# A change to a kernel

A Trainium2 kernel in Tile. Each change is traced through the code before it is run; then its result is given, and at the end why.

## The inputs

From the reference program:

~~~python
D_MODEL = 1024
BATCH = 1
SEQ = 256
DEPTH = 1
GRID_W = 64
CTX_LEN = 256
MIX_WIDTH = D_MODEL // 2
HEAD_DIM = 64
GQA_HEADS = MIX_WIDTH // HEAD_DIM
GQA_KV_HEADS = GQA_HEADS // 4
NA_HEADS = MIX_WIDTH // HEAD_DIM
NA_WIN_ROWS = 8
NA_WIN_COLS = 16
FOURIER_WIDTH = MIX_WIDTH
FOURIER_GROUPS = 4
FOURIER_GROUP_DIM = FOURIER_WIDTH // FOURIER_GROUPS
CONV_WIDTH = MIX_WIDTH
CONV_KERNEL = 31
N_BRANCHES = 4
N_EXPERTS = 16
N_EXPERT_GROUPS = 4
EXPERTS_PER_GROUP = N_EXPERTS // N_EXPERT_GROUPS
TOP_K = 2
EXPERT_FF = D_MODEL // 2
Q_BLOCK = 128
ROPE_THETA = 10000.0
EPS = 1e-6
ATTN_SCALE = HEAD_DIM ** -0.5
GQA_Q_WIDTH = GQA_HEADS * HEAD_DIM
GQA_KV_WIDTH = GQA_KV_HEADS * HEAD_DIM
NA_WIDTH = NA_HEADS * HEAD_DIM
PROJ_SIZES = (GQA_Q_WIDTH, GQA_KV_WIDTH, GQA_KV_WIDTH, NA_WIDTH, NA_WIDTH, NA_WIDTH,
              FOURIER_WIDTH, 2 * CONV_WIDTH, N_BRANCHES * D_MODEL)
PROJ_SPLITS = tuple(int(v) for v in np.cumsum(PROJ_SIZES)[:-1])
DEPTH_2 = 2
AAA_LORA = 64
def setup_inputs(seed=0):
    out = dict(first_inputs(seed))
    for name, value in second_inputs(seed + 1).items():
        if name != "x":
            out[name + "_2"] = value
    return out
def setup_inputs(seed=0):
    import zlib
    import numpy as np
    out = dict(_drawn_inputs(seed))
    spreads = {}
    factors = {'norm1_g': 4.086,
     'q_norm_g': 4.741,
     'k_norm_g': 8.0,
     'na_rpb': 8.0,
     'conv_b': 4.76,
     'conv_norm_g': 6.525,
     'ada_b_2': 3.993,
     'rw_w1_2': 8.0,
     'rw_w2_2': 8.0,
     'rw_a0_2': 5.172,
     'rw_a1_2': 5.127,
     'rw_a2_2': 4.966,
     'rw_kk_2': 8.0,
     'rw_ka_2': 8.0,
     'rw_gn_g_2': 7.905,
     'rw_gn_b_2': 6.078,
     'kv_ada_w_2': 7.07,
     'kv_ada_b_2': 8.0,
     'kv_knorm_2': 33.1,
     'fx_qnorm_2': 33.011,
     'moe_bgrp_2': 7.682,
     'moe_bexp_2': 5.97}
    for name, (base, spread) in spreads.items():
        noise = np.random.default_rng([zlib.crc32(name.encode()), seed]).standard_normal(out[name].shape)
        drawn = base * np.exp(spread * noise) if base else spread * noise
        out[name] = __import__('jax').numpy.asarray(drawn.astype(out[name].dtype))
    for name, factor in factors.items():
        out[name] = (out[name] * factor).astype(out[name].dtype)
    return out
~~~

## The kernel

This version passes the check below. Parts that the changes do not touch are left out, as marked.

~~~python
import itertools
import math
from contextlib import ExitStack, contextmanager
import numpy as np
import concourse.bass as bass
import concourse.tile as tile
from concourse import mybir
from concourse._compat import with_exitstack
FT = mybir.dt.float32
FR = mybir.dt.float32r
I32 = mybir.dt.int32
AF = mybir.ActivationFunctionType
OP = mybir.AluOpType
AX = mybir.AxisListType
ET = mybir.EngineType
NEG = -1.0e30
EM5 = math.exp(-0.5)
ALPHA = 4 ** 0.25
RING = 3
LIVE, EVERY, PROJ, FILL, TAIL = 3, 5, 2, 4, 3
PARTS = ((0, 4), (4, 6))
FILL_1 = 12
GROUP = 4
SIDE_TAPS, LATE = 2, 1
BATCH1, STATIC1 = 64, 2
BATCH2, STATIC2 = 32, 2
MORE = {"mixer": 1, "moe1": 3, "moe2a": 3, "moe2b": 3}
HALVES = {"mixer": 2, "fox": 2}
SIZES = (64, 128, 256, 512, 1024, 2048)
POOLS = {"mixer": (9, 4, 5, 7, 13, 3), "moe1": (12, 4, 9, 4, 8, 4), "rwkv": (7, 19, 14, 14, 6, 7),
         "moe2a": (12, 4, 8, 3, 11, 3), "fox": (12, 4, 10, 18, 9, 4), "moe2b": (12, 4, 8, 3, 11, 3)}
WIN_COLS = [(0, 512), (512, 768), (768, 1280), (1280, 1792), (1792, 2304), (2304, 2816),
            (2816, 3328), (3328, 3840)] + [(3840 + 512 * i, 4352 + 512 * i) for i in range(8)]
def tile_keys():
    keys = [("mod", i) for i in range(12)] + [("win", i) for i in range(16)] + [("nab",)]
    keys += [("wb", n) for n in range(4)] + [("wo", i) for i in range(2)]
    keys += [("m1", e, i) for e in range(16) for i in range(3)]
    keys += [("ada", l, i) for l in range(2) for i in range(12)] + [("kva", i) for i in range(4)]
    keys += [("kr", i) for i in range(4)] + [("v", i) for i in range(4)]
    keys += [("lora1",), ("lora2",), ("lora3",)]
    keys += [("rwo", i) for i in range(2)] + [("kvw", i) for i in range(4)]
    keys += [("wqg", i) for i in range(4)] + [("fwo", i) for i in range(2)]
    keys += [("m2", l, e, i) for l in range(2) for e in range(32) for i in range(3)]
    return keys
KEYS = tile_keys()
INDEX = {k: i for i, k in enumerate(KEYS)}
def rows(w, k):
    n = w.shape[-1]
    return np.ascontiguousarray(w.reshape(k, 128, n).transpose(1, 0, 2)).reshape(128, k * n)
def gate_up(g, u, n):
    s = np.stack([g.reshape(4, 128, n, 512 // n), u.reshape(4, 128, n, 512 // n)], axis=3)
    return s.transpose(1, 0, 2, 3, 4).reshape(128, 4096)
def na_bias(rpb):
    t = np.arange(256)
    r, c = t // 64, t % 64
    st = np.clip(c - 8, 0, 48)
    dr = r[None, :] - r[:, None] + 7
    dc = c[None, :] - c[:, None] + 15
    ok = (c[None, :] >= st[:, None]) & (c[None, :] < st[:, None] + 16)
    b = rpb[:, dr, np.clip(dc, 0, 30)]
    b = np.where(ok[None], b, np.float32(NEG))
    return b.reshape(8, 2, 128, 256).transpose(2, 0, 1, 3).reshape(128, 4096)
# ... lines 63 to 120 left out
def col(v):
    v = np.asarray(v)
    return v.reshape(-1, 128).T
PF_ITEMS = [("c", 8), ("c_ctx", 8), ("c_2", 8), ("b_mod", 48), ("norm1_g", 8), ("norm2_g", 8),
# ... lines 125 to 131 left out
PF_N = _n
def pack_features(a):
    parts = []
    for k, w in PF_ITEMS:
# ... lines 136 to 140 left out
        elif k in ("kn", "qn"):
            v = np.tile((a["kv_knorm_2"] if k == "kn" else a["fx_qnorm_2"][0]).reshape(64, 1), (2, 1))
# ... lines 143 to 153 left out
PB_ITEMS = [("q_norm_g", 64), ("k_norm_g", 64), ("router_bias", 16), ("rb0", 36), ("rb1", 36),
# ... lines 155 to 159 left out
PB_N = _n
PR_ITEMS = ["final", "lng0", "lnb0", "lng1", "lnb1", "lng2", "lnb2",
# ... lines 162 to 180 left out
CS_AT = {}
# ... lines 182 to 186 left out
    def add(name, v, which=0):
        n = sum(x.shape[1] for x in sets[which])
        v = np.asarray(v, np.float64).reshape(128, -1).astype(np.float32)
        CS_AT[name] = (which, n, n + v.shape[1])
        sets[which].append(v)
# ... lines 192 to 227 left out
CST, CSR, DFT = constants()
class Kernel:
    def __init__(self, ctx, tc, io):
        self.tc, self.nc, self.io = tc, tc.nc, io
        nc = self.nc
        pool = lambda name, bufs, **k: ctx.enter_context(tc.tile_pool(name=name, bufs=bufs, **k))
# ... lines 234 to 237 left out
        self.cst = self.p1.tile([128, CST.shape[1]], FT, name="cst")
        self.pf = self.p1.tile([128, PF_N], FT, name="pf")
        self.pb = self.p1.tile([128, PB_N], FT, name="pb")
# ... lines 241 to 243 left out
        self.x = self.p1.tile([128, 2, 1024], FT, name="x")
        nc.scalar.dma_start(self.x, io["x"].rearrange("(t p) d -> p t d", p=128))
        self.ident = self.c("ident")
        self.rc = self.p1.tile([128, 16], FT, name="rc")
        self.par = 0
        self.xT = []
        self.pools, self.folds, self.line, self.raw, self.ready = {}, [], [], [], []
# ... lines 251 to 253 left out
    def work(self, phase):
        with ExitStack() as st:
            for size, n in zip(SIZES, POOLS[phase]):
                self.pools[size] = st.enter_context(self.tc.tile_pool(name=f"{phase}{size}", bufs=n))
            self.n_more = MORE.get(phase, 0)
            if self.n_more:
                self.more = st.enter_context(self.tc.tile_pool(name=f"{phase}ring", bufs=self.n_more))
            self.turn, self.halves = 0, phase in HALVES
            self.n_raw = HALVES.get(phase, 0)
            if self.n_raw:
                self.raws = st.enter_context(self.tc.tile_pool(name=f"{phase}raw", bufs=self.n_raw))
# ... lines 265 to 267 left out
    def c(self, name):
        i, a, b = CS_AT[name]
        return (self.csr if i else self.cst)[:, a:b]
    def f(self, name):
        a, b = PF_AT[name]
        return self.pf[:, a:b]
    def b(self, name):
        a, b = PB_AT[name]
        return self.pb[:, a:b]
    def t(self, n, dt=FT):
        size = min(v for v in SIZES if v >= n)
        x = self.pools[size].tile([128, size], dt, name=f"w{size}", tag="w")
        return x[:, :n]
    def bank(self):
        return self.pp.tile([128, 512], FT, name="bank", tag="bank")
    def mm(self, out, lhsT, rhs, start=True, stop=True, **k):
        self.nc.tensor.matmul(out, lhsT, rhs, start=start, stop=stop, **k)
    def tr(self, out, x):
        self.nc.tensor.transpose(out, x, self.ident)
    def copy(self, out, x, eng=None):
        if eng is None:
            self.par ^= 1
            eng = "vs"[self.par]
        if eng == "v":
            self.nc.vector.tensor_copy(out, x)
        elif eng == "s":
            self.nc.scalar.activation(out, x, AF.Copy)
        else:
            self.nc.gpsimd.tensor_copy(out, x)
    def ring(self, half=False, dt=FT):
        if half or not self.more:
            pool = self.pr
        elif self.halves and (self.line or self.raw or self.ready):
            pool = self.more
        else:
            pool = self.pr if self.turn < RING else self.more
            self.turn = (self.turn + 1) % (RING + self.n_more)
        return pool.tile([128, 4096], dt, name="wt", tag="wt")
    def w(self, *key):
        x = self.ring()
        n = 4096
        if key[0] == "win":
            n = 8 * (WIN_COLS[key[1]][1] - WIN_COLS[key[1]][0])
        else:
            n = {"lora1": 2304, "lora2": 2048, "lora3": 2048, "v": 2048}.get(key[0], 4096)
        self.nc.sync.dma_start(x[:, :n], self.io["w"][INDEX[key]][:, :n])
        return x[:, :n]
    def parts(self, out, x, sub=None):
        self.copy(out[0], x, "s")
        (sub or self.nc.vector).tensor_sub(out[1], x, out[0])
    def stream(self, *keys):
        for key in keys:
            self.line += [(key, i) for i in range(1 if key == ("win", 1) else 2)]
    def ahead(self):
        while self.line and len(self.raw) < self.n_raw:
            key, i = self.line.pop(0)
            h = self.raws.tile([128, 2048], FT, name="raw", tag="raw")
            self.nc.sync.dma_start(h, self.io["w"][INDEX[key]][:, 2048 * i:2048 * i + 2048])
            self.raw.append((key, h))
    def split_ready(self, n=3, sub=None):
        while len(self.ready) < n and self.raw:
            key, h = self.raw.pop(0)
            x = self.ring(True, FR)
            parts = [x[:, :2048], x[:, 2048:]]
            self.parts(parts, h, sub)
            self.ready.append((key, parts))
            self.ahead()
    def half(self, key):
        self.split_ready()
        k, parts = self.ready.pop(0)
        assert k == key
        return parts
    def mm3(self, out, x, w, start, stop):
        self.mm(out, x[0], w[0], start, False)
        self.mm(out, x[0], w[1], False, False)
        self.mm(out, x[1], w[0], False, stop)
    def dense3(self, key, h, width, out, side=None, nk=8):
        banks = [self.bank()[:, :width] for _ in h]
        n = 2048 // width
        for k0 in range(0, nk, n):
# ... lines 348 to 352 left out
            while self.later:
                self.later.pop(0)()
            if side:
                side()
        for c, p in enumerate(banks):
            out(c, p)
    def affine(self, out, x, a, b, eng=None):
        if eng is None:
            self.par ^= 1
            eng = "vs"[self.par]
        if eng == "v":
            self.nc.vector.tensor_scalar(out, x, a, b, op0=OP.mult, op1=OP.add)
        else:
            self.nc.scalar.activation(out, x, AF.Identity, bias=b, scale=a)
    def scaled(self, out, x, a, eng):
        if eng == "v":
            self.nc.vector.tensor_scalar(out, x, a, None, op0=OP.mult)
        else:
            self.nc.scalar.activation(out, x, AF.Copy, scale=a)
    def sqrt_next(self):
        self.nc.scalar.activation(self.t(1), self.c("eps")[:, 0:1], AF.Sqrt)
    def rsqrt(self, ss, n, eps):
        self.nc.scalar.activation(ss, ss, AF.Sqrt, bias=self.c("eps")[:, eps:eps + 1], scale=1.0 / n)
        self.nc.vector.reciprocal(ss, ss)
    def columns(self, names, x, at):
        self.nc.gpsimd.memset(x, 0.0)
        for i, n in enumerate(names):
            self.nc.scalar.activation(x[:, :, at + i], self.f(n), AF.Silu)
        return x
    def matvec(self, key, cs, p, first):
        if self.next_fill and self.next_fill[0] == key:
            t = self.next_fill[1]
        else:
            t = self.w(*key)
        self.next_fill = None
        t = t.rearrange("p (k n) -> p k n", k=8)
        for i in range(2):
            for j in range(4):
                kk = 4 * i + j
                self.mm(p[32 * j:32 * j + 32], cs[:, kk, :], t[:, kk, :], first and i == 0, i == 1,
                        skip_group_check=True)
    def folded(self, p, n, out, bias):
        m = self.t(512)
        self.copy(m, p, "s" if self.line else "v")
        def fold():
            q = self.bank()
            for b in range(4):
                self.mm(q[:, GROUP * b:GROUP * b + n], m[:, 128 * b:128 * b + 128], self.c("fold")[:, :n])
            q = q[:, :4 * GROUP].rearrange("p (b v) -> p v b", v=GROUP)
            self.nc.vector.tensor_add(out.rearrange("p (v b) -> p v b", b=4), q[:, :n],
                                      bias.rearrange("p (v b) -> p v b", b=4))
        self.folds.append(fold)
    def both(self, p, at):
        m = self.t(512)
        self.copy(m, p, "v")
        def fold():
            q = self.bank()
            for b in range(4):
                self.mm(q[:, 2 * b:2 * b + 2], m[:, 128 * b:128 * b + 128], self.c("fold")[:, :2])
            for v, out in enumerate((self.modx, self.modc)):
                self.nc.vector.tensor_add(out[:, at:at + 4], q[:, v:8:2], self.f("b_mod")[:, at:at + 4])
        self.folds.append(fold)
    def flush(self, group=True):
        if group and self.group:
            p, n, out, bias, at = self.group
            self.group = None
            self.folded(p, n, out[:, at:at + 4 * n], bias[:, at:at + 4 * n])
        while self.folds:
            self.folds.pop()()
    def fill(self, key, cs, out, bias, at):
        self.flush(False)
        if not self.group:
            self.group = [self.bank(), 0, out, bias, at]
        v = self.group[1]
        self.matvec(key, cs[:, :, GROUP - 1 - v:GROUP + 31 - v], self.group[0], v == 0)
        self.group[1] += 1
        if v == GROUP - 1:
            p, n, out, bias, at = self.group
            self.group = None
            self.folded(p, n, out[:, at:at + 4 * n], bias[:, at:at + 4 * n])
    def fill_ahead(self, upto):
        if self.n_fills - len(self.fills) < upto and self.fills and not self.next_fill:
            key = self.fills[0][0]
            self.next_fill = (key, self.w(*key))
    def setup_mods(self):
        n = GROUP + 31
        cs1, cs2 = (self.columns([v], self.p1.tile([128, 8, n], FT, name=v), GROUP - 1) for v in ("c", "c_2"))
        self.modx = self.p1.tile([128, 48], FT, name="modx")
        self.modc = self.p1.tile([128, 16], FT, name="modc")
        self.ada = self.p1.tile([128, 96], FT, name="ada")
        self.kva = self.p1.tile([128, 16], FT, name="kva")
# ... lines 444 to 450 left out
    def filler(self, upto=36):
        if self.n_fills - len(self.fills) < upto and self.fills:
            self.fill(*self.fills.pop(0))
            return True
    def need(self, upto):
        while self.n_fills - len(self.fills) < upto:
            self.fill(*self.fills.pop(0))
            if self.halves:
                self.fill_ahead(upto)
        self.flush()
    def spread(self, out, v, plus=0.0, by=1.0):
        for h in range(2):
            p = self.bank()
            for kk in range(4):
                self.mm(p[:, 128 * kk:128 * kk + 128],
                        v[:, 4 * h + kk:4 * h + kk + 1].to_broadcast([128, 128]), self.ident)
            if by == 1.0:
                self.nc.scalar.activation(out[:, 512 * h:512 * h + 512], p, AF.Identity,
                                          bias=self.c("eps")[:, 3:4] if plus else 0.0)
            else:
                self.nc.vector.tensor_scalar(out[:, 512 * h:512 * h + 512], p, plus, by, op0=OP.add, op1=OP.mult)
    def row(self, name, queue=None):
        x = self.t(1024)
        i = PR_ITEMS.index(name)
        (queue or self.nc.gpsimd).dma_start(x, self.io["pr"][i:i + 1].to_broadcast([128, 1024]))
        return x
# ... lines 477 to 489 left out
    def features(self, x):
        y = [self.t(1024, FR), self.t(1024, FR)]
        for i, p in enumerate(self.transposed(x)):
            self.parts([v[:, 512 * i:512 * i + 512] for v in y], p)
        return [v.rearrange("p (k n) -> p k n", k=8) for v in y]
    def transposed(self, x):
        banks = [self.bank(), self.bank()]
        for kk in range(8):
            self.tr(banks[kk // 4][:, 128 * (kk % 4):128 * (kk % 4) + 128], x[:, 128 * kk:128 * kk + 128])
        return banks
    def features_of(self, banks, a, b):
        y = [self.t(1024, FR), self.t(1024, FR)]
        for i in range(2):
            v = self.t(512)
            for j in range(4):
                kk = 4 * i + j
                self.affine(v[:, 128 * j:128 * j + 128], banks[i][:, 128 * j:128 * j + 128],
                            a[:, kk:kk + 1], b[:, kk:kk + 1], "sv"[i])
            self.parts([h[:, 512 * i:512 * i + 512] for h in y], v)
        return [v.rearrange("p (k n) -> p k n", k=8) for v in y]
    def rms(self, x, scratch):
        ss = self.t(1)
        self.nc.scalar.activation(scratch, x, AF.Square, accum_out=ss)
        self.rsqrt(ss, 1024, 0)
        return ss
    def stats(self):
        return self.t(12).rearrange("p (c n) -> p c n", c=2)
    def norm_of(self, st):
        nc = self.nc
        ag = self.t(nc.vector.BN_AGGR_DIM)
        nc.vector.bn_aggr(ag, st)
        r = self.t(1)
        nc.scalar.activation(r, ag[:, 1:2], AF.Sqrt, bias=self.c("eps")[:, 1:2])
        nc.vector.reciprocal(r, r)
        return ag[:, 0:1], r
    def normalise(self, x, st):
        mean, r = self.norm_of(st)
        self.nc.vector.tensor_scalar(x, x, mean, r, op0=OP.subtract, op1=OP.mult)
        self.xT.append(self.transposed(x))
    def fold_in(self, scale, shift, g, b=None):
        nc = self.nc
        nc.gpsimd.tensor_scalar(scale, scale, 1.0, None, op0=OP.add)
        if b is not None:
            t = self.t(8)
            nc.gpsimd.tensor_mul(t, scale, b)
            nc.gpsimd.tensor_add(shift, shift, t)
        nc.gpsimd.tensor_mul(scale, scale, g)
    def ln(self, i):
        v = self.f("ln")[:, 16 * i:16 * i + 16]
        return v[:, :8], v[:, 8:]
    def fold_router(self, w, n, A, B, out, plus=None):
        w = w.rearrange("p (k n) -> p k n", k=8)
        p = self.bank()
        for kk in range(8):
            self.mm(p[:, :n], B[:, kk:kk + 1].to_broadcast([128, 128]), w[:, kk, :], kk == 0, kk == 7)
        if plus is None:
            self.nc.vector.tensor_copy(out, p[:, :n])
        else:
            self.nc.vector.tensor_add(out, plus, p[:, :n])
        self.nc.gpsimd.tensor_mul(w, w, A[:, :, None].to_broadcast([128, 8, n]))
    def fold_moe2(self, l):
        a = self.ada[:, 48 * l:48 * l + 48]
        self.fold_in(a[:, 32:40], a[:, 24:32], *self.ln(2 * l))
        rb = self.b(f"rb{l}")
        self.fold_router(self.f("r2")[:, 288 * l:288 * l + 288], 36, a[:, 32:40], a[:, 24:32], rb, rb)
    def restore(self, x, out, g, b=None, by=None):
        nc = self.nc
        def row(name):
            v = self.row(name, nc.scalar)
            if by:
                nc.gpsimd.tensor_scalar(v, v, by, None, op0=OP.mult)
            return v
# ... lines 562 to 570 left out
    def dense(self, key, hT, width, out, tts=(0, 1), nk=8):
        t = self.w(*key).rearrange("p (k n) -> p k n", k=nk)
        for tt in tts:
            p = self.bank()
            for kk in range(nk):
                self.mm(p[:, :width], hT[:, kk, 128 * tt:128 * tt + 128], t[:, kk, :width],
                        kk == 0, kk == nk - 1)
            out(tt, p[:, :width])
    def head_ss(self, p, n, out):
        sq = self.t(n * 64)
        self.nc.scalar.activation(sq, p, AF.Square)
        self.nc.vector.reduce_sum(out, sq.rearrange("p (h d) -> p h d", d=64), axis=AX.X)
# ... lines 583 to 615 left out
    def attention_unit(self, qT, kT, j, v_at, yT, bias=None):
        nc = self.nc
        P = {}
# ... lines 619 to 637 left out
        PT = {}
# ... lines 639 to 654 left out
    def mixer(self, x):
# ... lines 656 to 661 left out
        def normed(src):
            tiles = []
            for tt in range(2):
                xn = self.t(1024)
                r = self.rms(src[tt], xn)
                nc.vector.tensor_scalar(xn, src[tt], r, None, op0=OP.mult)
                tiles.append(xn)
            return tiles
# ... lines 670 to 687 left out
        A = self.t(16)
# ... lines 689 to 701 left out
        def turned(k, out, scale=None):
            q = self.bank()
            for j in range(4):
                self.tr(q[:, 128 * j:128 * j + 128], k[:, 128 * j:128 * j + 128])
            q = q.rearrange("p (j n) -> p j n", j=4)
            if scale is None:
                self.copy(out, q)
            else:
                nc.scalar.activation(out, q, AF.Copy, scale=scale)
        def gkv(c, p):
            self.copy(kraw[:, c], p[:, :128], "v")
            self.copy(vg[:, c], p[:, 128:256], "s")
            self.head_ss(p[:, :128], 2, ss[:, 16 + 2 * c:18 + 2 * c])
        def to_nkT(c, p):
            k = self.t(512)
            self.copy(k, p)
            self.later.append(lambda: turned(k, nkT[:, :, 128 * c:128 * c + 128]))
        q = self.t(1024).rearrange("p (t n) -> p t n", t=2)
        def gq(tt, p):
            self.copy(q[:, tt], p, "v")
            self.head_ss(p, 8, ss[:, 8 * tt:8 * tt + 8])
# ... lines 723 to 754 left out
        y, done, at, bias = {}, set(), {}, []
        def na_bias(j):
            t = self.pools[1024].tile([128, 1024], FT, name="nab", tag="nab", bufs=2)
            nc.sync.dma_start(t, self.io["w"][INDEX["nab",]][:, 1024 * j:1024 * j + 1024])
            bias.append(lambda a, tt: t.rearrange("p (h t n) -> p h t n", h=2, t=2)[:, a, tt])
        def attention():
            live = []
            todo = [(0, j) for j in range(4)] + [(1, j) for j in range(4)]
            while todo or live:
# ... lines 764 to 773 left out
                if todo and (todo[0][0] == 0 or "nqT" in at):
                    n, j = todo.pop(0)
                    if n not in y:
                        y[n] = four(FR), four(FR)
# ... lines 778 to 846 left out
        four_it = fourier()
        def side(n_fills=FILL_1 - LATE):
            next(att, None)
            if self.filler(n_fills):
                self.fill_ahead(FILL_1)
            next(att, None)
            if "u" in at:
                next(four_it, None)
            if "z" in at:
                for _ in range(SIDE_TAPS):
                    next(conv, None)
        za = self.t(1024).rearrange("p (t n) -> p t n", t=2)
        self.dense3(("win", 6), hT, 512, lambda tt, p: self.copy(za[:, tt], p), side)
        def glu(tt, p):
            s = self.t(512)
            nc.scalar.activation(s, p, AF.Tanh, scale=0.5)
            nc.vector.scalar_tensor_tensor(s, s, 1.0, za[:, tt], op0=OP.add, op1=OP.mult)
            self.later.append(lambda: turned(s, zT[:, :, 128 * tt:128 * tt + 128], 0.5))
            if tt == 1:
                self.later.append(lambda: at.update(z=True))
        self.dense3(("win", 7), hT, 512, glu, side)
        u = self.t(1024).rearrange("p (t n) -> p t n", t=2)
        self.dense3(("win", 5), hT, 512, lambda tt, p: self.copy(u[:, tt], p), side)
        at["u"] = u
        nqT = four()
        def to_nqT(tt, p):
            k = self.t(512)
            self.copy(k, p)
            self.later.append(lambda: turned(k, nqT[:, :, 128 * tt:128 * tt + 128], 0.125))
        self.dense3(("win", 2), hT, 512, to_nqT, side)
        na_bias(0)
        acc = self.t(2048).rearrange("p (t d) -> p t d", t=2)
        def branch(n, first, last):
            for i in range(2):
                s = slice(512 * i, 512 * i + 512)
                gate = [self.t(512), self.t(512)]
                def out(tt, p):
                    nc.scalar.activation(gate[tt], p, AF.Tanh, scale=0.5)
                self.dense3(("win", 8 + 2 * n + i), hT, 512, out, side)
                if n < 2:
                    while not all((n, j) in done for j in range(4)):
# ... lines 888 to 896 left out
                                 k == 0, k == 3)
                for tt, p in enumerate(banks):
                    o = acc[:, tt, s] if first else gate[tt]
                    nc.vector.scalar_tensor_tensor(o, gate[tt], 1.0, p, op0=OP.add, op1=OP.mult)
                    if not first:
                        (nc.vector if last else nc.gpsimd).tensor_add(acc[:, tt, s], acc[:, tt, s], gate[tt])
            del y[n]
        for n in order:
            branch(n, n == order[0], n == order[-1])
            at["nqT"] = nqT
            if n != order[-1]:
                side()
        self.need(FILL_1)
        m = self.modx
        self.fold_in(m[:, 32:40], m[:, 24:32], self.f("norm2_g"))
        self.fold_router(self.f("w_router"), 16, m[:, 32:40], m[:, 24:32], self.rc)
        g1 = self.t(1024)
        self.spread(g1, self.modx[:, 16:24], by=0.5)
        aT = [self.features(acc[:, tt]) for tt in range(2)]
        for i in range(2):
            def out(tt, p, i=i):
                s = slice(512 * i, 512 * i + 512)
                y = self.t(512)
                nc.vector.tensor_mul(y, p, g1[:, s])
                nc.vector.tensor_add(x[:, tt, s], x[:, tt, s], y)
                if i == 1:
                    self.xT.append(self.transposed(x[:, tt]))
            self.dense3(("wo", i), aT, 512, out)
        return x
    def first_max(self, v, n, iota):
        nc = self.nc
        m, k = self.t(2), self.t(2)
        eq = self.t(2 * n).rearrange("p (t n) -> p t n", t=2)
        bc = lambda x: x[:, :, None].to_broadcast([128, 2, n])
        nc.vector.reduce_max(m, v, axis=AX.X)
        nc.vector.tensor_tensor(eq, v, bc(m), op=OP.is_equal)
        nc.vector.tensor_mul(eq, eq, iota[:, None, :n].to_broadcast([128, 2, n]))
        nc.vector.reduce_max(k, eq, axis=AX.X)
        nc.vector.tensor_tensor(eq, eq, bc(k), op=OP.is_equal)
        return eq, m
    def router(self, w, n):
        p = self.bank()
        w = w.rearrange("p (k n) -> p k n", k=8)
        for tt, banks in enumerate(self.xT):
            xT = [self.t(512), self.t(512)]
            for v, q, e in zip(xT, banks, "vs"):
                self.copy(v, q, e)
            for kk in range(8):
                self.mm(p[:, n * tt:n * tt + n], xT[kk // 4][:, 128 * (kk % 4):128 * (kk % 4) + 128], w[:, kk, :],
                        kk == 0, kk == 7)
        self.xT = []
        return p[:, :2 * n].rearrange("p (t n) -> p t n", t=2)
    def put(self, acc, x):
        for q, v in enumerate(acc):
            self.mm(v, self.ident, x[q // 2][:, 512 * (q % 2):512 * (q % 2) + 512], False, False, skip_group_check=True)
    def zeroed(self):
        zero = self.t(512, FR)
        self.nc.gpsimd.tensor_scalar(zero, self.cst[:, :512], 0.0, None, op0=OP.mult)
        acc = [self.bank() for _ in range(4)]
        for q in acc:
            self.mm(q, zero[:, :128], zero, True, False, skip_group_check=True)
        return acc
    def experts(self, E, key, src, A, B, M, gates, gt, batch, static, acc, extra, end=lambda: None):
        nc, tc = self.nc, self.tc
        nt = 128 // batch
        p = self.bank()
        self.mm(p[:, :2 * E], self.c("utS"), M.rearrange("p t n -> p (t n)"), True, False, skip_group_check=True)
        self.mm(p[:, E:2 * E], self.c("ones"), M[:, 0], False, True, skip_group_check=True)
        pos = self.t(2 * E).rearrange("p (t n) -> p t n", t=2)
        nc.vector.scalar_tensor_tensor(pos, p[:, :2 * E].rearrange("p (t n) -> p t n", t=2), 1.0, M,
                                       op0=OP.add, op1=OP.mult)
        oh = self.t(2 * batch * E).rearrange("p (t e s) -> p t e s", t=2, e=E)
        iota = self.c("iota")[:, None, :batch]
        def one_hot(lo, hi):
            for tt in range(2):
                nc.vector.tensor_tensor(oh[:, tt, lo:hi], iota.to_broadcast([128, hi - lo, batch]),
                                        pos[:, tt, lo:hi][:, :, None].to_broadcast([128, hi - lo, batch]),
                                        op=OP.is_equal)
        def gather(onehot, n, out):
            for k2 in range(0, 8, 2):
                p = self.bank()
                for i in range(2):
                    for tt in range(2):
                        self.mm(p[:, n * i:n * i + n], src[:, tt, 128 * (k2 + i):128 * (k2 + i) + 128], onehot(tt),
                                tt == 0, tt == 1)
                for i in range(2):
                    self.affine(out[:, k2 + i, :], p[:, n * i:n * i + n], A[:, k2 + i:k2 + i + 1],
                                B[:, k2 + i:k2 + i + 1], "vs"[k2 // 2 % 2])
                yield
        def feed(x, ws, side=lambda: None):
            p = self.bank()
            w = 1024 // nt
            for kk in range(8):
                wg = ws[kk // 4].rearrange("p (k j n) -> p k j n", k=4, j=nt)
                for j in range(nt):
                    self.mm(p[batch * j:batch * j + batch, :w], x[:, kk, :], wg[:, kk % 4, j, :], kk == 0, kk == 7)
            s = self.t(w // 2)
            nc.scalar.activation(s, p[:, :w // 2], AF.Silu)
            nc.vector.tensor_mul(s, s, p[:, w // 2:w])
            side()
            p = self.bank()
            nc_ = w // 256
            for c in range(nc_):
                self.tr(p[:, 128 * c:128 * c + 128], s[:, 128 * c:128 * c + 128])
            hT = self.t(w // 2)
            self.copy(hT, p[:, :w // 2], "v")
            side()
            wd = ws[2].rearrange("p (j n) -> p j n", j=4)
            p = self.bank()
            for j in range(nt):
                for c in range(nc_):
                    o = 128 * c + batch * j
                    for q in range(nt):
                        self.mm(p[batch * q:batch * q + batch, :w], hT[:, o:o + batch],
                                wd[:, nc_ * j + c, w * q:w * q + w], j + c == 0, j + c == nt + nc_ - 2)
            return p
        def gather_out(y, p):
            w = 1024 // nt
            for q in range(nt):
                r, c = slice(batch * q, batch * q + batch), slice(w * q, w * q + w)
                nc.vector.tensor_mul(y[:, c], p[r, :w], gt[r, c])
        def combine(gT, y):
            for tt in range(2):
                for h in range(2):
                    self.mm(acc[2 * tt + h], gT[:, 128 * tt:128 * tt + 128], y[:, 512 * h:512 * h + 512],
                            False, False, skip_group_check=True)
                    yield
        def later(b, ps_, gt_, ws):
            o = self.t(2 * batch).rearrange("p (t s) -> p t s", t=2)
            g = self.t(2 * batch).rearrange("p (t s) -> p t s", t=2)
            d = self.t(2)
            bc = lambda v: v[:, :, None].to_broadcast([128, 2, batch])
            nc.vector.tensor_scalar(d, ps_, -float(batch) * b, None, op0=OP.add)
            nc.vector.tensor_tensor(o, iota.to_broadcast([128, 2, batch]), bc(d), op=OP.is_equal)
            x = self.t(8 * batch).rearrange("p (k n) -> p k n", k=8)
            for _ in gather(lambda tt: o[:, tt], batch, x):
                pass
            nc.vector.tensor_mul(g, o, bc(gt_))
            p = self.bank()
            for tt in range(2):
                self.tr(p[:batch, 128 * tt:128 * tt + 128], g[:, tt])
            gT = self.t(256)
            self.copy(gT[:batch], p[:batch, :256], "s")
            y = self.t(1024)
            gather_out(y[:batch], feed(x, ws))
            for _ in combine(gT[:batch], y[:batch]):
                pass
        xg = {}
        def take(lo, n):
            x = self.t(8 * batch * n).rearrange("p (k n) -> p k n", k=8)
            for j in range(n):
                xg[lo + j] = x[:, :, batch * j:batch * j + batch]
            yield from gather(lambda tt: oh[:, tt, lo:lo + n, :], batch * n, x)
        gTs = {}
        def weigh(lo):
            g = self.pools[256].tile([128, 2, nt, batch], FT, name="gates", tag="gates", bufs=2)
            for tt in range(2):
                nc.gpsimd.tensor_mul(g[:, tt], oh[:, tt, lo:lo + nt, :],
                                     gate[:, tt, lo:lo + nt][:, :, None].to_broadcast([128, nt, batch]))
            yield
            p = self.bank()
            for tt in range(2):
                self.tr(p[:, 128 * tt:128 * tt + 128], g[:, tt].rearrange("p e s -> p (e s)"))
            gTs[lo] = self.t(256)
            self.copy(gTs[lo], p[:, :256], "s")
            yield
        def add(lo, y):
            yield from combine(gTs.pop(lo), y)
        half = nt // 2
        one_hot(0, half)
        gate = gates()
        for _ in take(0, half):
            pass
        one_hot(half, E)
        most = 256 // batch
        nb = self.t(64)
        cnt = self.pools[64].tile([1, 64], I32, name="cnt", tag="cnt", bufs=1)
        p = self.bank()
        for tt in range(2):
            self.mm(p[:, :E], self.c("ones"), M[:, tt], tt == 0, tt == 1)
        nc.vector.tensor_scalar(nb[:1, :E], p[:1, :E], 0.0, None, op0=OP.is_gt)
        for b in range(1, most):
            nc.vector.scalar_tensor_tensor(nb[:1, :E], p[:1, :E], float(batch * b), nb[:1, :E],
                                           op0=OP.is_gt, op1=OP.add)
        nc.vector.reduce_max(nb[:1, E:E + 1], nb[:1, :E], axis=AX.X)
        nc.vector.tensor_copy(cnt[:, :E + 1], nb[:1, :E + 1])
        engines = [ET.PE, ET.DVE, ET.Activation]
        def side():
            for _ in itertools.islice(todo, 3 if nt == 2 else 2):
                pass
        for e in range(E):
            ws = [self.w(*key(e), i) for i in range(3)]
            if e % nt == 0:
                todo = [take(half, half)] if e == 0 else []
                if e + nt < E:
                    todo.append(take(e + nt, nt))
                if e:
                    todo.append(add(e - nt, ym))
                todo.append(weigh(e))
                todo = itertools.chain(*todo)
                ym = self.t(1024)
            r = slice(batch * (e % nt), batch * (e % nt) + batch)
            gather_out(ym[r], feed(xg.pop(e), ws, side))
            if e % nt == nt - 1:
                for _ in todo:
                    pass
            if e:
                next(extra, None)
            n = nc.values_load(cnt[0:1, e:e + 1], engines=engines,
                               skip_runtime_bounds_check_because="a count of batches of 256 tokens")
            for b in range(1, static):
                with tc.If(n > b):
                    later(b, pos[:, :, e], gate[:, :, e], ws)
        for _ in extra:
            pass
        end()
        for _ in add(E - nt, ym):
            pass
        self.overflow(E, key, cnt, pos, gate, static, most, later)
    def overflow(self, E, key, cnt, pos, gate, static, most, later):
        nc, tc = self.nc, self.tc
        n = nc.values_load(cnt[0:1, E:E + 1],
                           skip_runtime_bounds_check_because="a count of batches of 256 tokens")
        ec = self.pools[64].tile([128, 1], FT, name="ec", bufs=1)
        base = INDEX[key(0) + (0,)]
        with tc.If(n > static):
            nc.vector.memset(ec, 1.0)
            with tc.For_i(0, E, 1) as e:
                ws = []
                for i in range(3):
                    x = self.pr.tile([128, 4096], FT, name="wt", tag="wt")
                    nc.sync.dma_start(x, self.io["w"][bass.ds(base + 3 * e + i, 1)].rearrange("o p n -> (o p) n"))
                    ws.append(x)
                sel = self.t(E)
                nc.vector.tensor_scalar(sel, self.c("iota")[:, :E], ec, None, op0=OP.is_equal)
                pe, ge = self.t(2), self.t(2)
                m = self.t(2 * E).rearrange("p (t n) -> p t n", t=2)
                for src, dst in ((pos, pe), (gate, ge)):
                    nc.vector.tensor_mul(m, src, sel[:, None, :].to_broadcast([128, 2, E]))
                    nc.vector.reduce_sum(dst, m, axis=AX.X)
                for b in range(static, most):
                    later(b, pe, ge, ws)
                nc.vector.tensor_scalar(ec, ec, 1.0, None, op0=OP.add)
    def moe1(self, x):
        nc = self.nc
        xn = self.t(2048).rearrange("p (t d) -> p t d", t=2)
        r = self.t(2)
        for tt in range(2):
            nc.scalar.activation(xn[:, tt], x[:, tt], AF.Square, accum_out=r[:, tt:tt + 1])
        p = self.router(self.f("w_router"), 16)
        self.rsqrt(r, 1024, 0)
        acc = self.zeroed()
        g2 = self.t(1024)
        self.spread(g2, self.modx[:, 40:48])
        v3 = lambda n: self.t(2 * n).rearrange("p (t n) -> p t n", t=2)
        sc, sel = v3(16), v3(16)
        for tt in range(2):
            nc.vector.scalar_tensor_tensor(sc[:, tt], p[:, tt], r[:, tt:tt + 1], self.rc, op0=OP.mult, op1=OP.add)
        nc.scalar.activation(sc, sc, AF.Sigmoid)
        for tt in range(2):
            nc.scalar.activation(xn[:, tt], x[:, tt], AF.Copy, scale=r[:, tt:tt + 1])
        nc.vector.tensor_add(sel, sc, self.b("router_bias")[:, None, :].to_broadcast([128, 2, 16]))
        pairs = self.t(48).rearrange("p (g n) -> p g n", n=6)
        s4 = sel.rearrange("p t (g n) -> p (t g) n", n=4)
        nc.vector.tensor_add(pairs[:, :, 0:3], s4[:, :, 0:3], s4[:, :, 1:4])
        nc.vector.tensor_add(pairs[:, :, 3:5], s4[:, :, 0:2], s4[:, :, 2:4])
        nc.vector.tensor_add(pairs[:, :, 5:6], s4[:, :, 0:1], s4[:, :, 3:4])
        gs = v3(4)
        nc.vector.reduce_max(gs.rearrange("p t g -> p (t g)"), pairs, axis=AX.X)
        g, _ = self.first_max(gs, 4, self.c("down"))
        nc.vector.tensor_scalar(g, g, -NEG, NEG, op0=OP.mult, op1=OP.add)
        nc.vector.tensor_add(s4, s4, g.rearrange("p t g -> p (t g)")[:, :, None].to_broadcast([128, 8, 4]))
        o1, _ = self.first_max(sel, 16, self.c("down"))
        nc.vector.scalar_tensor_tensor(sel, o1, 2 * NEG, sel, op0=OP.mult, op1=OP.add)
        o2, _ = self.first_max(sel, 16, self.c("down"))
        M, gate, ss = v3(16), v3(16), self.t(2)
        nc.vector.tensor_add(M, o1, o2)
        def gates():
            nc.vector.tensor_mul(gate, M, sc)
            nc.vector.reduce_sum(ss, gate, axis=AX.X)
            nc.vector.reciprocal(ss, ss)
            nc.vector.tensor_mul(gate, gate, ss[:, :, None].to_broadcast([128, 2, 16]))
            return gate
        def extra():
            self.put(acc, (x[:, 0], x[:, 1]))
            yield
            self.fold_in(self.ada[:, 8:16], self.ada[:, 0:8], self.f("final"))
            yield
        self.experts(16, lambda e: ("m1", e), xn, self.modx[:, 32:40], self.modx[:, 24:32], M, gates, g2,
                     BATCH1, STATIC1, acc, extra(), self.sqrt_next)
        sq = self.t(512)
        for tt in range(2):
            ss = self.t(2)
            for h in range(2):
                nc.scalar.activation(sq, acc[2 * tt + h], AF.Square, accum_out=ss[:, h:h + 1])
            nc.vector.tensor_add(ss[:, :1], ss[:, :1], ss[:, 1:])
            self.rsqrt(ss[:, :1], 1024, 0)
            for h in range(2):
                self.scaled(x[:, tt, 512 * h:512 * h + 512], acc[2 * tt + h], ss[:, :1], "vs"[h])
            self.xT.append(self.transposed(x[:, tt]))
        return x
    def moe2(self, l, x):
        nc = self.nc
        a = self.ada[:, 48 * l:48 * l + 48]
        p = self.router(self.f("r2")[:, 288 * l:288 * l + 288], 36)
        acc = self.zeroed()
        gt = self.t(1024)
        self.spread(gt, a[:, 40:48], plus=1.0)
        v3 = lambda n: self.t(2 * n).rearrange("p (t n) -> p t n", t=2)
        bc = lambda v, n: v[:, :, None].to_broadcast([128, 2, n])
        lg = v3(36)
        nc.vector.tensor_add(lg, p, self.b(f"rb{l}")[:, None, :].to_broadcast([128, 2, 36]))
        gl, el = lg[:, :, :4], lg[:, :, 4:]
        g, m = self.first_max(gl, 4, self.c("down"))
        nc.vector.tensor_scalar(g, g, -NEG, NEG, op0=OP.mult, op1=OP.add)
        el3 = el.rearrange("p t (g n) -> p t g n", g=4)
        nc.vector.tensor_add(el3, el3, g[:, :, :, None].to_broadcast([128, 2, 4, 8]))
        o1, m1 = self.first_max(el, 32, self.c("down"))
        el2 = v3(32)
        nc.vector.scalar_tensor_tensor(el2, o1, 2 * NEG, el, op0=OP.mult, op1=OP.add)
        o2, m2 = self.first_max(el2, 32, self.c("down"))
        M = v3(32)
        nc.vector.tensor_add(M, o1, o2)
        def gates():
            ex, pg = v3(4), self.t(2)
            nc.vector.tensor_sub(ex, gl, bc(m, 4))
            e8, z = v3(32), self.t(2)
            nc.vector.tensor_sub(e8, el, bc(m1, 32))
            nc.scalar.activation(ex, ex, AF.Exp)
            nc.scalar.activation(e8, e8, AF.Exp)
            nc.vector.reduce_sum(pg, ex, axis=AX.X)
            nc.vector.reciprocal(pg, pg)
            nc.vector.reduce_sum(z, e8, axis=AX.X)
            nc.vector.reciprocal(z, z)
# ... lines 1231 to 1238 left out
        def extra():
            if l == 0:
                for v in (self.kva, self.ada[:, 48:64]):
                    self.fold_in(v[:, 8:16], v[:, 0:8], *self.ln(1))
            xr = [self.t(1024), self.t(1024)]
            yield from self.restore(x, xr, f"lng{2 * l}", f"lnb{2 * l}", ALPHA)
            self.put(acc, xr)
            yield
            if l == 1:
                last.extend(self.row(f"ln{v}3", nc.scalar) for v in "gb")
        last = []
        self.experts(32, lambda e: ("m2", l, e), x, a[:, 32:40], a[:, 24:32], M, gates, gt, BATCH2, STATIC2, acc, extra(), self.sqrt_next)
        for tt in range(2):
            st, banks = self.stats(), acc[2 * tt:2 * tt + 2]
# ... lines 1253 to 1266 left out
    def moe2a(self, x):
        return self.moe2(0, x)
    def moe2b(self, x):
        return self.moe2(1, x)
    def rwkv(self, x):
# ... lines 1272 to 1274 left out
        for tt, banks in enumerate(self.xT):
            for kk in range(8):
                self.affine(hT[:, kk, 128 * tt:128 * tt + 128], banks[kk // 4][:, 128 * (kk % 4):128 * (kk % 4) + 128],
                            ada[:, 8 + kk:9 + kk], ada[:, kk:kk + 1], "vs"[kk // 4])
        self.xT = []
        for _ in self.restore(x, (x[:, 0], x[:, 1]), "final"):
# ... lines 1281 to 1285 left out
        def new2():
            return self.t(2048).rearrange("p (k n) -> p k n", k=8)
        def mix(i, out=None):
            if out is None:
                out = new2()
            for kk in range(8):
                nc.vector.scalar_tensor_tensor(out[:, kk], xx[:, kk], mu[:, i, kk:kk + 1], hT[:, kk],
                                               op0=OP.mult, op1=OP.add)
            return out
# ... lines 1295 to 1301 left out
        def low(m, lo, p, out, act):
            for kk in range(8):
                self.mm(p[:, :256], l1[:, kk, lo:lo + p.shape[0]], m[:, kk, :], kk == 0, kk == 7)
            nc.scalar.activation(out, p[:, :256], act)
# ... lines 1306 to 1315 left out
        def project():
            for q in range(4):
                k, r, v = (self.t(512).rearrange("p (t n) -> p t n", t=2) for _ in range(3))
                par = self.pools[256].tile([128, 3, 256], FT, name="rw", tag="rw", bufs=2)
# ... lines 1320 to 1340 left out
        proj, live, tick, last = project(), [], 0, -99
        state = dict(more=True, n=0, done=0)
        st = [self.stats(), self.stats()]
        def out_part(wo, a, b):
            for tt in range(2):
                for i, w in enumerate(wo):
                    p = self.bank()
                    for kk in range(a, b):
                        self.mm(p, yTs[0][:, kk, 128 * tt:128 * tt + 128], w[kk], kk == a, kk == b - 1)
                    self.sum_up(x, p, gt, tt, i, ALPHA if a == 0 else 1.0, st[tt] if b == 8 else None)
                    yield
        def outs():
            self.spread(gt, ada[:, 16:24], plus=1.0)
            yield
            for i in range(2):
                wo.append([self.t(2048), self.t(2048)])
                for j, v in enumerate(wo[i]):
                    nc.sync.dma_start(v, self.io["w"][INDEX["rwo", i]][:, 2048 * j:2048 * j + 2048])
                wo[i] = [v[:, 512 * kk:512 * kk + 512] for v in wo[i] for kk in range(4)]
            for a, b in PARTS:
                while state["done"] < b:
                    yield "wait"
                yield from out_part(wo, a, b)
        gt, wo, parts = self.t(1024), [], outs()
        def dense():
            state["n"] += 1
            if not state["more"]:
                if state["n"] % 2 or next(parts, "wait") == "wait":
                    self.filler(36)
            elif state["n"] % FILL == 0:
                self.filler(36)
            elif len(todo) < 2:
                state["more"] = next(proj, "end") != "end"
                if not state["more"]:
                    mixed.clear()
# ... lines 1376 to 1386 left out
        while state["more"] or todo or live:
            if todo and len(live) < LIVE and tick >= last + EVERY:
                live.append(todo.pop(0))
                last = tick
            for i, g in enumerate(list(live)):
# ... lines 1392 to 1405 left out
        return x
    def sum_up(self, x, p, gt, tt, i, alpha, st=None):
        nc = self.nc
        s = slice(512 * i, 512 * i + 512)
        y = self.t(512)
        nc.vector.tensor_mul(y, p, gt[:, s])
        nc.vector.scalar_tensor_tensor(x[:, tt, s], x[:, tt, s], alpha, y, op0=OP.mult, op1=OP.add)
        if st is not None:
            nc.vector.bn_stats(st[:, i], x[:, tt, s])
            if i == 1:
                self.normalise(x[:, tt], st)
    def wkv(self, pair, k, r, v, par, wl, al, gl, l2, l3, yTs):
# ... lines 1418 to 1424 left out
        def tok():
            return self.t(256).rearrange("p (t n) -> p t n", t=2)
# ... lines 1427 to 1441 left out
        PC = self.t(1)
# ... lines 1443 to 1470 left out
        AR, BK = (self.t(512).rearrange("p (w n) -> p w n", w=2) for _ in range(2))
# ... lines 1472 to 1484 left out
        def products(w):
            out = self.t(1024).rearrange("p (i t x n) -> p i t x n", i=2, t=2, x=2)
            for i, h in heads:
                p = self.bank().rearrange("p (t x n) -> p t x n", t=2, x=2)
                for tt in range(2):
                    self.mm(p[:, tt], BK[h, w, tts[tt]], AR[h, :, tts[tt]])
                nc.vector.tensor_mul(out[:, i], p, ut[:, None].to_broadcast([128, 2, 2, 128]))
            return [out[:, :, :, x].rearrange("p i t n -> p (i t) n") for x in range(2)]
# ... lines 1493 to 1497 left out
        for c, o in enumerate(blocks):
            self.copy(Nc[o], N[o, :, o], "vs"[c % 2])
        yield
        nc.vector.tensor_mul(off, Nc, rep("d4", 4))
        nc.vector.transpose(f2(D), f2(off))
        yield
        def times(L, Rr):
            p = self.bank()
            for g in range(4):
                for o in blocks:
                    self.mm(p[o, 32 * g:32 * g + 32], L[o, g, :], Rr[o, g, :])
            return p[:, :128]
        F = mat()
# ... lines 1511 to 1513 left out
        T, TT, L = mat(), mat(), self.t(256).rearrange("p (g n) -> p g n", n=64)
        nc.vector.tensor_add(f2(T), times(off, F), f2(D))
        X = D
# ... lines 1517 to 1545 left out
        for tt in range(2):
# ... lines 1547 to 1585 left out
            if tt == 0:
                S = S1
# ... lines 1588 to 1611 left out
    def fox(self, x):
# ... lines 1613 to 1655 left out
        def sums_T():
            for y in ys:
                p = self.bank()
                for tt in range(2):
                    self.tr(p[:, 128 * tt:128 * tt + 128], y[:, tt])
                y = self.t(256)
                self.copy(y, p[:, :256], "s")
                fT.append(y)
# ... lines 1664 to 1673 left out
                def turn():
                    q = self.bank()
                    for j in range(4):
                        self.tr(q[:, 128 * j:128 * j + 128], y[:, 128 * j:128 * j + 128])
                    nc.vector.tensor_scalar(dst[:, 4 * i:4 * i + 4, 128 * tt:128 * tt + 128],
                                            q.rearrange("p (j n) -> p j n", j=4), scale, eighth,
                                            op0=OP.mult, op1=OP.mult)
# ... lines 1681 to 1737 left out
        steps = [(0,), (0, 1), (1, 2), (2, 3), (0, 3, 4), (1, 4, 5), (2, 5, 6), (3, 6, 7)]
        def side():
            for j in steps.pop(0):
                next(units[j])
        def gates(i):
            def out(tt, p):
                g = gate[:, tt, 512 * i:512 * i + 512]
                nc.scalar.activation(g, p, AF.Tanh, scale=0.5)
                nc.vector.tensor_scalar(g, g, 1.0, None, op0=OP.add)
            return out
        for i in range(2):
            self.dense3(("wqg", 2 + i), hq, 512, gates(i), side)
            self.dense3(("kvw", 2 + i), hk, 512,
                        lambda tt, p: self.copy(v[:, tt, 512 * i:512 * i + 512], p), side)
        hk.clear()
        hq.clear()
        for j in (4, 5, 6, 7, 7):
            next(units[j])
        for _ in back:
            pass
        gt = self.t(1024)
        self.spread(gt, ada[:, 16:24], plus=1.0, by=0.5)
        oT = [self.features(gate[:, tt]) for tt in range(2)]
        self.fold_moe2(1)
        st = [self.stats(), self.stats()]
        for i in range(2):
            self.dense3(("fwo", i), oT, 512, lambda tt, p: self.sum_up(x, p, gt, tt, i, ALPHA, st[tt]))
        return x
    def run(self, phases):
        x = self.x
        self.setup_mods()
        for ph in phases:
            with self.work(ph):
                x = getattr(self, ph)(x)
PHASES = ["mixer", "moe1", "rwkv", "moe2a", "fox", "moe2b"]
@with_exitstack
def tile_kernel(ctx: ExitStack, tc: tile.TileContext, io, phases=PHASES):
    Kernel(ctx, tc, io).run(phases)
def arrays_of(a, keys=KEYS):
    a = {k: np.asarray(v) for k, v in a.items()}
    w = np.zeros((len(KEYS), 128, 4096), np.float32)
    for k in keys:
        t = pack_tile(k, a)
        w[INDEX[k], :, :t.shape[1]] = t
    pb, pr, pq = pack_rows(a)
    return {"x": np.ascontiguousarray(a["x"][0]), "ctx": np.ascontiguousarray(a["ctx"][0]), "w": w,
            "pf": pack_features(a), "pb": pb, "pr": pr, "pq": pq, "cst": CST, "csr": CSR, "dft": DFT}
def kernel(**inputs):
    import concourse.bacc as _bacc
    from concourse.bass_utils import run_bass_kernel_spmd as _run
    arrays = arrays_of(inputs)
    nc = _bacc.Bacc("TRN2", target_bir_lowering=False, num_devices=1)
    io = {n: nc.dram_tensor(f"in_{n}", a.shape, mybir.dt.from_np(a.dtype), kind="ExternalInput").ap()
          for n, a in arrays.items()}
    io["out"] = nc.dram_tensor("out_0", (256, 1024), FT, kind="ExternalOutput").ap()
    with tile.TileContext(nc) as tc:
        tile_kernel(tc, io)
    r = _run(nc, [{f"in_{n}": a for n, a in arrays.items()}], core_ids=[0])
    return r.results[0]["out_0"].reshape(1, 256, 1024)
~~~

## The check

Each version is built for the chip and then run in the instruction-level simulator with its race detector on. The run must end, and the outputs must be finite and agree with the reference within bounds. A version can fail by a data race, a semaphore race, a deadlock, NaN or inf, wrong values, a read of memory that it has not written, or a refusal by the build. The simulator fills memory that was never written with NaN and refuses most reads of bytes that still belong to an earlier tile. Tile gives a tile its slot at its first write; tiles of one tag take their slots in the order in which the code first writes them, while other ready work may be reordered; a deadlock over slots is found when the kernel is built.

## Change 1, to the kernel above

~~~diff
--- before.py
+++ after.py
@@ -1096,7 +1096,7 @@
                 todo = itertools.chain(*todo)
                 ym = self.t(1024)
             r = slice(batch * (e % nt), batch * (e % nt) + batch)
-            gather_out(ym[r], feed(xg.pop(e), ws, side))
+            p = feed(xg.pop(e), ws, side)
             if e % nt == nt - 1:
                 for _ in todo:
                     pass
@@ -1107,6 +1107,7 @@
             for b in range(1, static):
                 with tc.If(n > b):
                     later(b, pos[:, :, e], gate[:, :, e], ws)
+            gather_out(ym[r], p)
         for _ in extra:
             pass
         end()
~~~

### Trace

1. The diff, in order.
   - Hunk 1: the statement `gather_out(ym[r], feed(xg.pop(e), ws, side))` becomes `p = feed(xg.pop(e), ws, side)`. It touches the last PSUM bank of `feed` (tag "bank") and the name `p` in `experts`.
   - Hunk 2: `gather_out(ym[r], p)` is placed at the end of the loop body, after the drain of `todo`, `next(extra, None)`, `values_load` and the `tc.If` blocks. It touches `ym` (pool 1024, tag "w"), `gt` and that same bank.

2. Names. Is `p` or `r` rebound between the two places? The lines between bind `n`, `b` and `_` only. `gather`, `feed`, `weigh` and `later` each assign their own local `p`, and no printed nested function reads the outer one. The earlier outer `p` (the count matmuls) had its last read in the `nb` lines before the loop. So `p` is the bank returned by `feed` for this `e`, and `r` is this expert's slice.

3. Who reads `ym`, and when? Take moe1: batch 64, nt 2.
   - e=0: `ym` is made and `feed` runs. Rows 0:64 are written at the end of the body.
   - e=1: `todo` is drained, and it holds take(1,1), take(2,2) and weigh(0), with no `add`. Rows 64:128 are written at the end.
   - e=2: `todo.append(add(e - nt, ym))` binds the old tile as an argument before `ym = self.t(1024)` rebinds the name. Both halves were already emitted in iterations 0 and 1.
   - e=3: the `side` calls inside `feed` finish that `add` on the old `ym`; the new rows are written afterwards to the new tile.
   - e=15: rows 64:128 are written, then `for _ in add(E - nt, ym)` reads all 128 rows.
   
   For moe2, nt is 4 and rows 0, 32, 64 and 96 are filled by e=28..31 before the last `add`. No read precedes its writer.

4. Can the held bank starve the others? `acc` holds four banks throughout, and the held `p` makes five. During the drain, `gather` uses one bank per yield, read by `affine`; `weigh` uses one, read by `copy`; `combine` takes none. In `later`, the gather, transpose and three `feed` banks come in sequence, each read before the next is needed. One further bank is enough, six in all. The pool's size is left out of the print, but moe1 already has the router's `p` unread while `zeroed` takes four and `spread` takes one, which is also six. The reads of a waiting bank never depend on `gather_out` of the held one. No slot cycle follows.

5. Does another matmul disturb the held bank? Its groups end with `j + c == nt + nc_ - 2` before the return. Later `start=True` matmuls go to other tiles, and two live tiles never share a bank. The Trainium skill's PSUM page says a first matmul clears bits rather than data, and only in its own bank. The held sums stay put until the VectorE multiply reads them.

6. Pool 1024 slots. The first write of `ym` moves after `later`'s `y`. Could that add a live tile?
   - The old version had `ym` live while `later`'s `y` was written; the new one takes its slot later.
   - Just after the moved write, the live set is what the old code had at the same point: `gt`, old `ym`, new `ym`, the `x` gathers and any rows held by `extra`.
   - `later`'s `y` is read by its own `combine`, so it is freed without `ym`.
   
   The peak does not rise.

7. The conditional. Is a write or a read of `p` trapped in a branch? The `feed` matmuls come before `tc.If(n > b)`, and `gather_out` is dedented outside the `for b` loop, so it runs whether or not the branch is taken. Only `later`'s own tiles and `acc` are written inside. With the branch taken, `acc` gets the overflow batch before this group's `add`; both are sums, so only the order in the old code's sense remains, since `add` came later there too.

8. Operands. `tensor_mul(y[:, c], p[r, :w], gt[r, c])` is unchanged: one PSUM input, SBUF output, VectorE. TensorE writes and VectorE reads of that bank are ordered by Tile's tracking of the tile. `extra` puts `x` or `xr` into `acc` and updates modulation columns in the printed parts; `gt` is not written there. `restore` is partly left out, but it receives neither `gt` nor `p`.

9. Weighing. The riskiest new access is the read of `p` after the drain and the conditional, with the bank held all that time. It is closed by separate bank tiles, by every other bank being consumed on its own, and by `add` taking `ym` only in the next group. Values are the same and only overlap is lost. The forecast is that the version passes.

Verdict before the run: it passes the check (chance of passing: 94 in 100).

### Result

The version deadlocked.

~~~text
DeadlockException: Deadlock detected!
Tile gates_4125 (needed by I-4126, InstTensorTensor from kernel.py::1054) is waiting for a slot of tag 'gates' (without tag= or offset=, a tile's tag is its name) of pool 'moe1256' (bufs=2); all of that tag's slots are held by gates_3519, gates_3825.
Tile wt_3634 (needed by I-3635, InstDMACopy from kernel.py::313) is waiting for a slot of tag 'wt' (without tag= or offset=, a tile's tag is its name) of pool 'ring' (bufs=3); all of that tag's slots are held by wt_3305, wt_3307, wt_3309.
Tile bank_3402 (needed by I-3395, BassTileConditionalBlock from kernel.py::1108) is waiting for a slot of tag 'bank' (without tag= or offset=, a tile's tag is its name) of pool 'psum' (bufs=8); only 5 of that tag's slots are held (by bank_3185, bank_3186, bank_3187, bank_3188, bank_3381), but this control-flow block can't start until as many are free as its body uses.
If the tiles on a line above must be live at the same time, raise bufs= for their tag or give some of them another tag.
  line 1794, in kernel: with tile.TileContext(nc) as tc:
~~~

## Trying a fix

The third line of the message is the root. In moe1 `acc` holds four banks, bank_3185 to bank_3188, and bank_3381 is the expert's `p`. Five of 8 are held, so three are free, and the block at line 1108, `tc.If(n > b)`, needs more at its start. The moved `gather_out(ym[r], p)` is the only reader that frees `p`, and it stands after that block: each waits for the other. Trace step 4 counted the body's banks as taken one by one. The other lines follow: the waiting `later` keeps wt_3305, wt_3307 and wt_3309 of `ring` (bufs=3), and the `gates` tiles (bufs=2) queue behind. One repair is to read `p` before the conditional. Placing the read just before `values_load` keeps the delay past the drain and `next(extra, None)`.

~~~diff
--- before.py
+++ after.py
@@ -1103,4 +1103,5 @@
             if e:
                 next(extra, None)
+            gather_out(ym[r], p)
             n = nc.values_load(cnt[0:1, e:e + 1], engines=engines,
                                skip_runtime_bounds_check_because="a count of batches of 256 tokens")
@@ -1108,5 +1109,4 @@
                 with tc.If(n > b):
                     later(b, pos[:, :, e], gate[:, :, e], ws)
-            gather_out(ym[r], p)
         for _ in extra:
             pass
~~~

With `p` read before the conditional, only the four `acc` banks are held at its start, so four are free, as in the passing kernel. During the drain `p` still makes five, but `gather` and `weigh` there take banks that are read independently of it. The remaining risk is that `ym` takes its 1024 slot after `next(extra, None)`, which runs the partly left-out `restore` lines; the tiles there should not wait for `ym`. The values are unchanged, so passing is very likely. Chance of passing: 92 in 100.

The patched version passed the check.

The run confirms that reading `p` before the conditional cures the deadlock; the patched version was not run on a chip. It keeps the delay past the drain and `next(extra, None)`, and gives up the delay past `values_load` and the `tc.If` blocks. That the tiles of `restore` do not wait for `ym` was a guess at left-out lines; the build found no deadlock there. No other printed place needs mending.

## Why change 1 failed

Code inside a Tile `If` is scheduled as one unit, and by the message it starts only with enough banks free for its body. The multiply could not slip ahead of it: for `e` = 0 it is the first write of `ym`, which shares pool and tag with `later`'s `y`, and those first writes keep code order. Before the change, `gather_out` stood directly after `feed`, ahead of the block.

On a chip. The build stops while the instructions are being ordered, so no program exists and nothing reaches a chip.

The trace in hindsight. Step 4 went wrong: "One further bank is enough, six in all ... No slot cycle follows." It counted `later` as if its instructions took and returned banks one by one, although they sit inside `tc.If`. Its comparison with the router's `p` plus `zeroed` and `spread` has no conditional in it, so it proves nothing here.

Step 7 visited the block but asked only about accesses trapped in a branch and about the order of the sums, not about slots. The printed order would have shown the danger: a bank live across the block, with its reader behind it, against a body that requests eight bank tiles (four in `gather`, one for the transpose, three in `feed`). The exact demand of the block is not printed, but the patched version passes with the `acc` banks alone held across it.

Step 6 noted that the first write of `ym` moves after `later`'s `y`, but it weighed only the peak of live tiles; that order is also what keeps the multiply behind the block. Its claim that `later`'s `y` is "freed without `ym`" fails too: the block that holds `y` waits for `p`, which only the write of `ym` frees. Step 9's "only overlap is lost" falls with step 4. The checks of names, of `ym` rows and of the closed accumulation groups in steps 2, 3 and 5 hold.

To carry over. When a change moves a tile's last read past a control-flow block such as `tc.If`, ask whether that read can still be ordered ahead of the block. If it cannot, count the tile as held when the block starts, and do not count the body's tiles one at a time.
